# A change to a kernel

A Trainium2 kernel in raw Bass. Each change is traced through the code before it is run; then its result is given, and at the end why.

## The inputs

From the reference program:

~~~python
D_MODEL = 1024
BATCH = 1
SEQ = 256
DEPTH = 1
CTX_LEN = 256
GRID_W = 64
GLA_HEADS = 4
GLA_DK = 128
GLA_DV = 256
GLA_RANK = 16
GLA_TAU = 16.0
GLA_CHUNK = 64
GLA_QK = GLA_HEADS * GLA_DK
GLA_V = GLA_HEADS * GLA_DV
RET_HEADS = 4
RET_DK = 128
RET_DV = 256
RET_CHUNK = 128
RET_QK = RET_HEADS * RET_DK
RET_V = RET_HEADS * RET_DV
ROPE_BASE = 10000.0
N_GROUPS = 4
EXPERTS_PER_GROUP = 8
N_EXPERTS = N_GROUPS * EXPERTS_PER_GROUP
TOP_K = 2
EXPERT_FF = 256
MOE_BLOCK = 128
NORM_EPS = 1e-6
IN_SPLITS = (GLA_QK, GLA_QK, GLA_V, GLA_V, GLA_RANK, GLA_RANK,
             RET_QK, RET_QK, RET_V, RET_V, D_MODEL, D_MODEL)
IN_WIDTH = sum(IN_SPLITS)
HEAD_DIM = 64
ROPE_THETA = 10000.0
EPS = 1e-6
ATTN_SCALE = HEAD_DIM ** -0.5
Q_BLOCK = 128
DSA_HEADS = 8
DSA_Q_RANK = 256
DSA_KV_RANK = 128
IDX_HEADS = 8
IDX_DIM = 64
IDX_SCALE = IDX_HEADS ** -0.5 * IDX_DIM ** -0.5
DSA_TOPK_MAX = 256
NSA_HEADS = 8
NSA_KV_HEADS = 2
NSA_GROUP = NSA_HEADS // NSA_KV_HEADS
CMP_BLOCK = 32
def setup_inputs(seed=0):
    out = dict(first_inputs(seed))
    for name, value in second_inputs(seed + 1).items():
        if name != "x":
            out[name + "_2"] = value
    return out
def setup_inputs(seed=0):
    import zlib
    import numpy as np
    out = dict(_drawn_inputs(seed))
    spreads = {}
    factors = {'b_router_group': 8.0,
     'b_router_expert': 2.759,
     'norm1_g_2': 2.772,
     'dsa_cq_g_2': 3.261,
     'dsa_ckv_g_2': 8.0,
     'idx_k_ln_g_2': 3.867,
     'idx_k_ln_b_2': 4.706,
     'dsa_qn_g_2': 8.0,
     'dsa_kn_g_2': 8.0,
     'nsa_cmp_pe_2': 8.0,
     'nsa_qn_g_2': 8.0,
     'nsa_kn_g_2': 8.0,
     'norm2_g_2': 8.0,
     'mem_norm_g_2': 8.0,
     'xq_norm_g_2': 8.0,
     'xk_norm_g_2': 8.0,
     'norm3_g_2': 9.602}
    for name, (base, spread) in spreads.items():
        noise = np.random.default_rng([zlib.crc32(name.encode()), seed]).standard_normal(out[name].shape)
        drawn = base * np.exp(spread * noise) if base else spread * noise
        out[name] = __import__('jax').numpy.asarray(drawn.astype(out[name].dtype))
    for name, factor in factors.items():
        out[name] = (out[name] * factor).astype(out[name].dtype)
    return out
~~~

## The kernel

This version passes the check below. Parts that the changes do not touch are left out, as marked.

~~~python
import numpy as np
import concourse.bass as bass
from concourse import mybir
from contextlib import ExitStack
F32 = mybir.dt.float32
U32 = mybir.dt.uint32
ALU = mybir.AluOpType
ACT = mybir.ActivationFunctionType
AX = mybir.AxisListType
P = 128
L = 256
NT = L // P
D = 1024
KD = D // P
HEADS, DK, DV = 4, 128, 256
# ... lines 16 to 36 left out
TW = 2048
TC = TW // KD
RING = 6
NB = 4
def const_layout():
# ... lines 42 to 45 left out
    at, where = 0, {}
    for name, n in sizes:
        where[name] = (at, n)
        at += n
    return where, at
def constants():
    where, n = const_layout()
    c = np.zeros((P, n), np.float32)
    def put(name, a):
        at, m = where[name]
# ... lines 56 to 75 left out
    qdec = np.stack([np.exp((t + 1.0) * lgf[:, None]), np.exp((L - t) * lgb[:, None])])
    put("qdec", np.broadcast_to(qdec[None], (P, 2, HEADS, L)))
    kdec = np.stack([np.exp((L - 1.0 - s.T)[:, :, None] * lgf), np.exp(s.T[:, :, None] * lgb)], 1) * DK ** -0.5
    put("kdec", kdec)
# ... lines 80 to 82 left out
    sign = np.where(i % 64 < 32, -1.0, 1.0)[:, None]
# ... lines 84 to 92 left out
    tri = np.where(i[None, :] <= i[:, None], 0.0, -BIG)
    put("causal", np.concatenate([tri, np.zeros((P, P)), tri], 1))
    put("cmask", np.where(end <= s.T[:, :, None], 0.0, -BIG))
# ... lines 96 to 102 left out
    def one(self):
        self.n += 1
        return self.n
# ... lines 106 to 110 left out
def offsets(table):
    at, where = 0, {}
    for name, n in table:
        where[name] = (at, n)
        at += n
# ... lines 116 to 123 stand in the diff
        sums.extend(names)
        freed.append(("sum", len(sums)))
    for j in range(2):
        tile(f"xk{j}")
    tile("xv0")
    sums.extend(["xkT0", "xkT1"])
    freed.append(("xv", 1))
    tile("lr")
    def folded(name):
        sums.extend(f"{name}.{n}" for n in range(4))
    def pair(name):
        pairs[name] = len(freed)
        folded(name)
        freed.extend([(f"{name}.3",)] * 2)
    weighted = iter(range(1, 17))
    def ada(many):
        freed.extend(("ada", ADA_STEPS * next(weighted)) for _ in range(many))
    tile("gq0")
# ... lines 142 to 175 stand in the diff
        pair(name)
    sums.extend(["yt11", "yt10"])
    for j in range(4):
        tile(f"wo{j}")
    sums.extend(["rt", "rank"])
    moe_at, moe_sums = len(freed), len(sums)
    for i in range(1, PAIRS, 2):
        freed.extend([("g", i + 1)] * 2 + [("u", i + 1)] * 2 + [("y", 2 * i + 2)] * 2)
    for j in range(3):
        tile(f"pj{j}")
    sums.extend(["cT0", "cT1"])
    tile("qi0", "qi1", "kvd", "qd0", "qd1")
    tile("pj3")
    sums.append("kb")
    sums.extend(f"hT{n}" for n in TURNS[:2])
    sums.append("hTi")
# ... lines 192 to 195 left out
    sums.append("hTd")
    sums.extend(f"hT{n}" for n in TURNS[2:7])
    sums.append("kcT")
    tile("pj6")
    sums.append(f"hT{TURNS[7]}")
    for p in range(2):
        folded(f"ao{p}")
        freed.extend([(f"ao{p}.3",)] * 2)
    for j in range(2):
        tile(f"xq{j}")
        sums.append(f"xqT{j}")
# ... lines 207 to 210 left out
    for p in range(1, 8):
        pair(f"fp{p}")
    freed.extend(("ffo", j + 1) for j in range(16))
    freed = [f if len(f) == 2 else ("sum", sums.index(f[0]) + 1) for f in freed]
    return sums, freed, pairs, moe_at, moe_sums
SUMS, FREED, PAIR_AT, MOE_AT, MOE_SUMS = plan()
NO = {name: n for n, name in enumerate(SUMS)}
# ... lines 218 to 226 left out
def program(nc, stream, cdram, coldram, rowdram, biasdram, x, ctxt, cvec, wlr_d, wr_d, mem, wukv_d, out):
    where, nconst = const_layout()
# ... lines 229 to 231 left out
    with st:
        def sb(name, shape):
            return st.enter_context(nc.sbuf_tensor(name, shape, F32))
        def sem(name):
            return st.enter_context(nc.semaphore(name))
        ring = sb("ring", [P, RING, TW])
        consts = sb("consts", [P, nconst])
# ... lines 239 to 241 left out
        hTc = sb("hTc", [P, KD * L])
        arena = sb("arena", [P, 26624])
        cv = sb("cv", [P, KD * 2])
        sc = sb("sc", [P, KD * 2])
        rM = sb("rM", [P, 2])
        mod1 = sb("mod1", [P, 32])
        mod2 = sb("mod2", [P, 16])
# ... lines 249 to 273 left out
        def C(name):
            at, n = where[name]
            return consts[:, at:at + n]
# ... lines 277 to 282 left out
        def region(at, *dims):
            n = int(np.prod(dims))
            v = arena[:, at:at + n]
            names = "abcd"[:len(dims)]
            if len(dims) == 1:
                return v
            return v.rearrange("p (%s) -> p %s" % (" ".join(names), " ".join(names)),
                               **{names[k]: dims[k] for k in range(1, len(dims))})
        ident, ones = C("ident"), C("ones")
        hl = hTl[:, :].rearrange("p (k t) -> p k t", k=KD)
        hc = hTc[:, :].rearrange("p (k t) -> p k t", k=KD)
        QK, V, ST, FA, LC, LL, CX, SC, GT = 0, 4096, 8192, 12288, 14336, 16384, 18432, 24576, 25600
# ... lines 295 to 297 left out
        ada_rows = region(QK, 2 * TC)
# ... lines 299 to 302 left out
        ada1 = [hTl[:, :], hTc[:, :], region(V + 2048, TW), region(ST, TW),
                region(LL, TW), region(LL + TW, TW), region(LL + 2 * TW, TW), region(LL + 3 * TW, TW)]
        spt = region(FA, 2, 2, 512)
        la = region(LC, 4, 2, HEADS * DK)
        gq, gk = region(QK, HEADS, L), region(QK + 1024, HEADS, L)
        rqk = region(QK + 2048, HEADS, 2, L)
        gv, rv = region(V, NT, HEADS * DV), region(V + 2048, NT, HEADS * DV)
        sg, sr = region(ST, HEADS, 2, DV), region(ST + 2048, HEADS, 2, DV)
        kd_g, kd_r = region(FA, 2, NT, 512), region(LC, 2, NT, 512)
        fac = [region(FA, 2048), region(LC, 2048)]
        gkc, gvc = region(CX, NT, 512), region(CX + 1024, NT, 1024)
        rkc, rvc = region(CX + 3072, NT, 512), region(CX + 4096, NT, 1024)
        folds_l, folds_c = region(ST, 4, 4, P), region(ST + 2048, 4, 4, P)
        parts_l, parts_c = region(SC, 4, 256), region(GT, 4, 256)
        folds_h, folds_g, folds_r = region(CX, 4, 4, P), region(FA, 4, 4, P), region(LC, 4, 4, P)
        sig = [region(CX + 2048, NT, 512), region(CX + 3072, NT, 512)]
        y2, u2 = region(GT, NT, 512), region(V + 2048, NT, 512)
        og = [hTc[:, :].rearrange("p (h v) -> p h v", h=8), region(CX + 4096, 8, DV)]
        scT = [region(SC, 512), region(SC + 512, 512)]
        gate = [region(GT, NT, DV), region(GT + 512, NT, DV)]
# ... lines 323 to 331 stand in the diff
        xn2 = region(QK, NT, D)
        rout = QK + 2048
# ... lines 334 to 345 left out
        first_rows, second_rows = region(LC + 2560, D), C("qdec").rearrange("p (q n) -> p q n", q=2)
# ... lines 347 to 349 left out
        spare = [hTl[:, :], hTc[:, :], region(SC, TW), region(CX, TW), region(CX + TW, TW), region(CX + 2 * TW, TW)]
# ... lines 351 to 410 left out
        turn_tables = C("decay")[:, 0:1536].rearrange("p (n f i e) -> p n f i e", n=6, f=2, i=NT)
# ... lines 412 to 417 left out
        wsum = [(region(22528, 2, 512), region(23552, 512), region(24064, 512), region(24576, 512)),
                (hTl[:, 0:1024].rearrange("p (k n) -> p k n", k=2), hTl[:, 1024:1536], hTl[:, 1536:2048], hTc[:, 0:512])]
        prod = {1: bank[6], 2: bank[4], 3: bank[0], 4: bank[1], 5: bank[5], 6: bank[7], 7: bank[2]}
        tile_loaded = [sem(f"tile_loaded{k}") for k in range(RING)]
        tables_in, consts_in, x_in, out_done = sem("tables_in"), sem("consts_in"), sem("x_in"), sem("out_done")
# ... lines 423 to 425 left out
        sum_ready, sum_taken = sem("sum_ready"), sem("sum_taken")
        ada_ready, rows_ready, adaT_ready, mod_ready = sem("ada_ready"), sem("rows_ready"), sem("adaT_ready"), sem("mod_ready")
# ... lines 428 to 434 stand in the diff
        la_ready, ctxk_ready = sem("la_ready"), sem("ctxk_ready")
        factors, scores, scores_taken, values, values_taken = (
# ... lines 437 to 450 left out
        main, more = Round("moe_"), Round("more_")
        main.ahead, more.ahead = 0, 2
# ... lines 453 to 456 left out
        raw_ready, raw_act, raw_dve = sem("raw_ready"), sem("raw_act"), sem("raw_dve")
# ... lines 458 to 497 left out
        def _(sp):
# ... lines 499 to 555 left out
            with sp.If(over > 0):
                sp.wait_ge(main.y_ready, 2 * PAIRS)
                with sp.Fori(0, L // CAP - 1) as r:
                    with sp.Fori(0, QUADS) as q:
                        for h in range(2):
                            for s in range(RING):
                                if s < 4:
                                    sp.wait_ge((more.g_done, more.u_done)[s // 2], r * PAIRS + (q * 2 + (h + 1)))
                                else:
                                    sp.wait_ge(more.y_ready, r * (2 * PAIRS) + (q * 4 + (2 * h + 2)))
# ... lines 566 to 568 left out
                sp.wait_ge(more.y_ready, 2 * PAIRS * (L // CAP - 1) + 4)
            for t in range(MOE_AT + MOE_RING, len(FREED)):
                load(t)
            for b, (i, n) in enumerate(((0, 1), (1, 0), (0, 0), (1, 1))):
# ... lines 573 to 577 left out
        def _(pool):
            pool.memset(sc32, 0.0).then_inc(cleared, 1)
            pool.wait_ge(squares, 2)
            pool.wait_ge(raw_ready, 4)
            pool.memset(lrT[64:65, :], 1.0).then_inc(cleared, 1)
# ... lines 583 to 586 left out
            scv = sc[:, :].rearrange("p (k c) -> p k c", c=2)
            ada_at = [t for t, (kind, _) in enumerate(FREED) if kind == "ada"]
            def tile_weighted(n):
                t = ada_at[n]
                pool.wait_ge(tile_loaded[t % RING], 16 * (t // RING + 1))
                w = ring[:, t % RING, :]
                for k in range(KD):
                    wk = w[:, TC * k:TC * k + TC]
                    pool.tensor_scalar(wk, wk, scv[:, k, 0:1], ones[:, 0:1], ALU.mult, ALU.mult).then_inc(ada_step, 1)
                pool.wait_ge(ada_step, ADA_STEPS * n + KD)
                pool.tensor_tensor(w[:, 0:1024], w[:, 0:1024], w[:, 1024:2048], ALU.add).then_inc(ada_step, 1)
                pool.wait_ge(ada_step, ADA_STEPS * n + KD + 1)
                pool.tensor_tensor(w[:, 0:512], w[:, 0:512], w[:, 512:1024], ALU.add).then_inc(ada_step, 1)
# ... lines 600 to 620 stand in the diff
            for n, gain in enumerate(("nsa_qn", "dsa_qn", "dsa_kn", "kn_slc", "kn_win", None)):
                for f, half, table, own in ((0, 0, c2, 0), (0, 1, c2, 1), (1, 0, n2, 1), (1, 1, s2, 0)):
                    d = turn_tables[:, n, f, :, 32 * half:32 * half + 32]
# ... lines 624 to 644 left out
        def _(act):
            step = Count()
            act.dma_start(consts[:, 0:P], cdram[:, 0:P]).then_inc(tables_in, 16)
            act.dma_start(cv[:, :], cvec).then_inc(cv_in, 16)
            taken = Count()
            def take(name):
                assert NO[name] == taken.n, (name, SUMS[taken.n])
                act.wait_ge(sum_ready, NO[name] + 1)
                return bank[NO[name] % NB]
            def copy(name, dst, func=ACT.Copy, scale=1.0, two=256):
                b = take(name)
                act.activation(dst, b[:, :].rearrange("p (a b) -> p a b", b=two), func, scale=scale).then_inc(sum_taken, 1)
                taken.one()
            def turn_scaled(name, dst, k, gain):
                b = take(name)
                for n in range(2):
                    act.activation(dst[:, 2 * k + n, :], b[:, 256 * n:256 * n + 256], ACT.Copy,
# ... lines 662 to 675 left out
            for k in (0, 2):
                act.wait_ge(raw_ready, k + 1)
                for n in range(2):
                    ins = act.activation(mT2[:, 2 * k + n, :], bank[4 + k][:, 256 * n:256 * n + 256], ACT.Copy,
# ... lines 680 to 682 left out
            act.activation(sc[:, :], cv[:, :], ACT.Silu).then_inc(sc_ready, 1)
            act.wait_ge(cleared, 1)
            act.activation(sc32[:, :, 0:2], cv[:, :].rearrange("p (k c) -> p k c", c=2), ACT.Silu).then_inc(sc_ready, 1)
# ... lines 686 to 689 left out
            def copy_rows(name, dst, r):
                b = take(name)
                for i in range(NT):
                    ins = act.activation(dst[:, i, :], b[:, 256 * i:256 * i + 256], ACT.Copy, scale=r[:, i:i + 1])
                ins.then_inc(sum_taken, 1)
                taken.one()
            act.wait_ge(r_ready, 1)
            for j in range(2):
                copy_rows(f"xk{j}", kx[:, :, TC * j:TC * j + TC], rM)
# ... lines 699 to 701 left out
            act.activation(ada_rows[:, 0:256], bank[4][:, 0:256], ACT.Copy).then_inc(rows_ready, 1)
# ... lines 703 to 707 left out
            act.activation(rt[:, 0:4], ms[:, 0:4], ACT.Sqrt).then_inc(roots, 1)
            copy_rows("xv0", vx[:, :, 0:TC], rM)
            for k in range(2):
# ... lines 711 to 717 stand in the diff
                for c, h in ((1, hc), (0, hl)):
                    ins = act.activation(h[:, k, :], bank[(X_AT + k) % NB][:, 256 * (1 - c):256 * (1 - c) + 256], ACT.Identity,
                                         bias=mod1[:, 2 * k + c:2 * k + c + 1],
# ... lines 721 to 723 left out
            for i in range(NT):
                ins = act.activation(vx[:, i, TC:2 * TC], bank[7][:, 256 * i:256 * i + 256], ACT.Copy, scale=rM[:, i:i + 1])
            b = take("lr")
            act.activation(lrT[0:64, 0:256], b[0:64, 0:256], ACT.Copy).then_inc(sum_taken, 1)
            taken.one()
            def folded(name, parts, firsts, between=None):
                at, part, _ = folded_at(name)
                act.wait_ge(sum_taken, at)
                for n in range(3):
# ... lines 733 to 735 left out
                    for c, (p, first) in enumerate(zip(parts, firsts)):
# ... lines 737 to 739 left out
                        ins = act.activation((p[:, 0, :], p[:, 1, :], first)[n], b, ACT.Copy)
                    ins.then_inc(part_taken, 1)
                for _ in range(4):
                    taken.one()
# ... lines 744 to 757 left out
            folded("gk", [parts_l, parts_c], [head_block(gk)(0, 0), gkc[:, 0, 0:256]])
            for p in range(2):
                folded(f"gv{p}", [parts_l, parts_c], [v[:, 0, 512 * p:512 * p + 256] for v in (gv, gvc)])
            act.wait_ge(la_ready, 8)
            act.wait_ge(sum_taken, taken.n)
            for d in range(2):
                for s in range(2):
                    b = take(f"e{d}{s}")
                    act.activation(kd_g[:, d, s, :], b[:, :], ACT.Exp, scale=-1.0 / TAU).then_inc(sum_taken, 1)
                    taken.one()
            folded("rk", [parts_l, parts_c], [head_block(rqk[:, :, 1, :])(0, 0), rkc[:, 0, 0:256]])
            for p in range(2):
# ... lines 770 to 775 stand in the diff
                copy(f"sr{h}", sr[:, h, :, :])
            def decays(h):
                b = take(f"fac{h}")
                B = b[:, :].rearrange("p (d t) -> p d t", d=2)
                f = fac[h % 2].rearrange("p (d s) -> p d s", d=2)
# ... lines 781 to 783 left out
                act.activation(m[:, 0, :, 0:2], B[:, :, 63:256:128], ACT.Copy, scale=1.0 / TAU).then_inc(act_step, 1)
                step.one()
                act.activation(m[:, 0, 0, 2:3], B[:, 0, 127:128], ACT.Copy, scale=1.0 / TAU).then_inc(act_step, 1)
                step.one()
                act.activation(m[:, 0, 1, 2:3], B[:, 1, 128:129], ACT.Copy, scale=1.0 / TAU).then_inc(act_step, 1)
                act.wait_ge(act_step, step.one())
                act.activation(m[:, 1, :, :], m[:, 0, :, :], ACT.Copy, scale=-1.0).then_inc(act_step, 1)
                act.wait_ge(act_step, step.one())
                for d in range(2):
# ... lines 793 to 810 left out
                    else:
                        last.then_inc(sum_taken, 1)
                        taken.one()
            def turned(i):
                act.wait_ge(values, i - 1)
                copy(f"fac{i}", fac[i % 2][:, 0:512].rearrange("p (a b) -> p a b", a=2))
            decays(0)
            copy("gate0", gate[0], func=ACT.Silu)
            for i in range(8):
# ... lines 820 to 823 left out
                if i < 7:
                    if i >= 1:
                        act.wait_ge(values_taken, i)
                    copy(f"gate{i + 1}", gate[(i + 1) % 2], func=ACT.Silu)
                else:
# ... lines 829 to 839 stand in the diff
                for h in ((0, 1, 2, 3), (4, 5, 6, 7))[n - 1]:
                    act.activation(og[1][:, h, :], og[1][:, h, :], ACT.Copy, scale=hvv[:, h, 1:2]).then_inc(head_root, 1)
            def gates_of(branch, p, between=None):
                s = sig[branch]
                folded(("mg", "mr")[branch] + str(p), [parts_l], [s[:, 0, 0:256]], between)
                act.wait_ge(sum_taken, taken.n)
                if (branch, p) == (0, 1):
                    for a in (1, 0):
                        copy(f"yt0{a}", yT[:, 2 * a:2 * a + 2, :])
                    for q, name in enumerate(("g2a", "g2b")):
                        act.wait_ge(gbc_ready, q + 1)
                        b = take(name)
                        act.activation(tmp[q], b[:, :], ACT.Copy).then_inc(sum_taken, 1)
                        taken.one()
                act.activation(s, s, ACT.Sigmoid).then_inc(sig_ready, 1)
            gates_of(0, 0, later_rows_scaled)
            for q, name in enumerate(("g1a", "g1b")):
                b = take(name)
                act.activation(tmp[q], b[:, :], ACT.Copy).then_inc(sum_taken, 1)
                taken.one()
            for k in range(8):
                if k < 4:
                    b = take(f"ot{k}")
                    act.activation(oT[:, 2 * k, :], b[:, 0:256], ACT.Copy, scale=col("gla_norm", 0)).then_inc(act_step, 1)
                    step.one()
                    act.activation(oT[:, 2 * k + 1, :], b[:, 256:512], ACT.Copy, scale=col("gla_norm", 1)).then_inc(sum_taken, 1)
                    taken.one()
                else:
                    copy(f"ot{k}", oT[:, 2 * k:2 * k + 2, :])
            b = take("rc")
            act.activation(rowc[:, :], b[:, 0:36], ACT.Copy).then_inc(sum_taken, 1)
            taken.one()
# ... lines 872 to 877 left out
            act.wait_ge(sum_taken, taken.n)
# ... lines 879 to 883 left out
            def raw_turned(phase, k, dst, gain):
                act.wait_ge(raw_ready, RAW[phase][0] + k + 1)
                act.activation(dst[:, 2 * k, :], bank[4 + 2 * (k % 2)][:, 0:256], ACT.Copy, scale=gain).then_inc(raw_act, 1)
# ... lines 887 to 902 left out
            act.activation(h2T[:, 7, :], bank[7][:, 0:256], ACT.Copy, scale=mod2[:, 15:16]).then_inc(raw_act, 1)
# ... lines 904 to 906 left out
            for i in range(NT):
                act.activation(xn2[:, i, :], hlat[:, i, :], ACT.Copy, scale=r0[:, i:i + 1]).then_inc(xn_ready, 1)
# ... lines 909 to 914 left out
            def experts(R, r):
                fills = KD * OCTS
                def gathered(o, k):
                    act.wait_ge(R.xg_ready, r * fills + (KD * o + k + 1))
                    act.activation(gathered_rows(o, k).rearrange("p (e j c) -> p j e c", e=8, j=NT),
                                   gather_bank(o, k)[:, :].rearrange("p (j e c) -> p j e c", e=8, j=NT),
                                   ACT.Identity, bias=mod2[:, k:k + 1], scale=mod2[:, 8 + k:9 + k]).then_inc(R.xg_taken, 1)
                for k in range(KD):
                    gathered(0, k)
                for n in range(PAIRS):
# ... lines 925 to 931 left out
                    act.activation(hT_PT[n % 2], bank[3][:, 0:384], ACT.Copy).then_inc(R.t_taken, 1)
# ... lines 933 to 938 left out
            with act.If(over > 0):
                with act.Fori(0, L // CAP - 1) as r:
                    experts(more, r)
                act.wait_ge(more.added, 2 * (L // CAP - 1) + 1)
# ... lines 943 to 950 left out
            for n in range(2):
                act.wait_ge(main.added, n + 1)
                for i in range(NT):
                    act.activation(hlat[:, i, 512 * n:512 * n + 512], acc[2 * i + n][:, :], ACT.Copy).then_inc(u_act, 1)
# ... lines 955 to 980 left out
            act.wait_ge(sum_taken, taken.n)
# ... lines 982 to 995 left out
            act.activation(cT[:, 2, :], b[:, 0:256], ACT.Copy, scale=col("ckv_g", 0)).then_inc(sum_taken, 1)
# ... lines 997 to 1003 left out
            act.activation(R[:, :, 16, :], bv[:, :, 0:HD], ACT.Copy).then_inc(act_step, 1)
            step.one()
            act.activation(VD, bv[:, :, HD:2 * HD], ACT.Copy).then_inc(sum_taken, 1)
# ... lines 1007 to 1012 left out
            act.wait_ge(sum_taken, taken.n)
# ... lines 1014 to 1019 left out
            def turned_key(name, q):
                b = take(name)
                act.activation(RT(q), b[:, 0:256], ACT.Copy).then_inc(sum_taken, 1)
# ... lines 1023 to 1034 left out
            act.wait_ge(sum_taken, taken.n)
# ... lines 1036 to 1040 left out
            def query_squares(n):
                act.wait_ge(sum_taken, taken.n)
# ... lines 1043 to 1045 left out
            for kv, dst in (("ck", KC), ("cv", VC)):
                for g in range(2):
                    b = take(f"{kv}{g}")
                    act.activation(dst[0:NCMP, g, :], b[0:NCMP, 0:HD], ACT.Copy).then_inc(sum_taken, 1)
# ... lines 1050 to 1067 left out
            def pair_turned(m):
                for half in range(2):
# ... lines 1070 to 1072 left out
                    act.activation(pT[m % 2][:, half, :], bank[2 + half][:, 0:384], ACT.Copy).then_inc(pt_taken, 1)
            def compressed_turned(n):
                for c in range(2):
                    act.wait_ge(pt_ready, 2 * (6 + 2 * n) + c + 1)
                    act.activation(PCT[0:NCMP, 8 * n + 4 * c:8 * n + 4 * c + 4, :],
                                   bank[2 + c][0:NCMP, :].rearrange("p (a b) -> p a b", a=4), ACT.Copy).then_inc(pt_taken, 1)
            def out_copied(k):
                act.activation(oT2[:, k:k + 2, :], bank[k // 2 % 2][:, :].rearrange("p (a b) -> p a b", a=2),
                               ACT.Copy).then_inc(o_read, 1)
# ... lines 1082 to 1085 left out
            act.activation(kcT[:, :, 0:NCMP], b[:, 0:32].rearrange("p (g n) -> p g n", g=2)[:, :, 0:NCMP],
                           ACT.Copy).then_inc(sum_taken, 1)
# ... lines 1088 to 1147 left out
            def query_turned(m):
# ... lines 1149 to 1151 left out
                act.activation(xPT[m % 2], bank[(NO["xp00"] + 2 + m % 2) % NB][:, :], ACT.Copy).then_inc(pt_taken, 1)
# ... lines 1153 to 1190 left out
        def _(pe):
            t = Count()
            done = Count()
            def tile():
                n = t.n
                pe.wait_ge(tile_loaded[n % RING], 16 * (n // RING + 1))
                t.one()
                return ring[:, n % RING, :].rearrange("p (k n) -> p k n", k=KD)
# ... lines 1199 to 1282 left out
            def columns_summed(name, at):
                b = fresh(name)
                pe.wait_ge(ada_step, ADA_STEPS * (at + 4))
                for k in range(KD):
                    mm = pe.matmul(b[:, k:k + 1], ada_sum(at + k // 2)[:, 128 * (k % 2):128 * (k % 2) + 128], ones[:, 0:1],
                                   start=True, stop=True, skip_group_check=True)
                mm.then_inc(sum_ready, 1)
            def rows_summed(name, at):
                b = fresh(name)
                pe.wait_ge(ada_step, ADA_STEPS * (at + 2))
# ... lines 1293 to 1295 left out
            def pool_tiles(many):
                for _ in range(many):
                    t.one()
# ... lines 1299 to 1329 left out
            pe.wait_ge(sc_ready, 2)
# ... lines 1331 to 1360 left out
            pe.wait_ge(cleared, 2)
            pe.wait_ge(sum_taken, NO["lr"] + 1)
            latents, context = (hl, folds_l), (hc, folds_c)
            for g in range(2):
# ... lines 1365 to 1369 left out
                    pe.matmul(bank[4 + n][:, :], lrT[0:65, 128 * (i % 2):128 * (i % 2) + 128],
                              own[0:65, 512 * d:512 * d + 512], start=True, stop=True).then_inc(z_ready, 1)
# ... lines 1372 to 1381 stand in the diff
                    b = fresh(f"e{d}{s}")
                    tri = after if d == 0 else before
                    other = 1 - s
                    cross = (d == 0 and s == 0) or (d == 1 and s == 1)
                    mm = pe.matmul(b[:, :], tri, la[:, s, d, :], start=True, stop=not cross)
                    if cross:
# ... lines 1388 to 1398 stand in the diff
                    b = fresh(f"{name}{h}")
                    for d in range(2):
# ... lines 1401 to 1404 left out
            cum = consts[:, where["upper"][0]:where["upper"][0] + 3 * P]
            def before_factors(i):
                b = fresh(f"fac{i}")
# ... lines 1408 to 1413 left out
                else:
                    mm = pe.matmul(b[:, :], C("perm"), rqk[:, i - HEADS, :, :], start=True, stop=True)
# ... lines 1416 to 1422 stand in the diff
                if i >= 1:
                    pe.wait_ge(scores_taken, i)
                if i < HEADS:
# ... lines 1426 to 1433 left out
                    states, v, h = sg, gv, i
                else:
# ... lines 1436 to 1439 left out
                    states, v, h = sr, rv, i - HEADS
                mm.then_inc(scores, 1)
# ... lines 1442 to 1448 stand in the diff
                for j in range(NT):
                    o = O[i % 2][:, 256 * j:256 * j + 256]
                    c = slice(128 * j, 128 * j + 128)
                    for s in range(NT):
                        pe.matmul(o, scT[i % 2][:, 256 * s + 128 * j:256 * s + 128 * j + 128],
                                  v[:, s, 256 * h:256 * h + 256], start=(s == 0), stop=False)
# ... lines 1455 to 1464 stand in the diff
                b = fresh(f"ot{k}")
                pe.wait_ge(og_ready, k + 1)
# ... lines 1467 to 1476 left out
            for k in range(KD):
                mm = pe.matmul(b[:, 0:36], mod2[:, k:k + 1].to_broadcast([P, P]), wrv[:, k, :],
# ... lines 1479 to 1489 stand in the diff
                pe.wait_ge(y_done, n + 1)
                turn(f"yt0{a}", y2, a)
# ... lines 1492 to 1499 left out
            for j in range(2):
                begun.append((fresh(f"wo{j}"), tile()))
                for c in range(2):
                    token_chunk(*begun[j], yT, c)
            for n, a in enumerate((1, 0)):
# ... lines 1505 to 1970 left out
        def _(dve):
# ... lines 1972 to 2057 left out
            def blocks_summed(name, parts, dsts, between=None):
# ... lines 2059 to 2089 left out
                for c, (p, dst) in enumerate(zip(parts, dsts)):
# ... lines 2091 to 2117 left out
            weights_fold("gk", *ring_tiles(PAIR_AT["gk"]))
            gates_added(1)
            blocks_summed("gk", [parts_l, parts_c], [head_block(gk), block_of(gkc, 0)])
            for p in range(2):
                folded(f"gv{p}", ring_tiles(PAIR_AT[f"gv{p}"]), [parts_l, parts_c], [block_of(gv, 512 * p), block_of(gvc, 512 * p)])
            for d in range(2):
# ... lines 2124 to 2130 stand in the diff
            for d in range(2):
                for s in range(2):
                    dve.tensor_tensor(kd_r[:, d, s, :].rearrange("p (h k) -> p h k", h=HEADS),
                                      rkc[:, s, :].rearrange("p (h k) -> p h k", h=HEADS),
                                      kdec[:, d, s, :].unsqueeze(2).broadcast_to([P, HEADS, DK]),
                                      ALU.mult).then_inc(ctxk_ready, 1)
            for p in range(2):
                folded(f"rv{p}", ring_tiles(PAIR_AT[f"rv{p}"]), [parts_l, parts_c], [block_of(rv, 512 * p), block_of(rvc, 512 * p)])
            folded("rq", ring_tiles(PAIR_AT["rq"]), [parts_l], [head_block(rqk[:, :, 0, :])])
            def gla_factors(h):
                dve.wait_ge(sum_taken, NO[f"fac{h}"] + 1)
                F = fac[h % 2].rearrange("p (d s) -> p d s", d=2)
                q2 = gq[:, h, :].unsqueeze(1).broadcast_to([P, 2, L])
                k2 = gk[:, h, :].unsqueeze(1).broadcast_to([P, 2, L])
# ... lines 2145 to 2147 left out
                for d in range(2):
# ... lines 2149 to 2151 left out
                    last = dve.tensor_tensor(F[:, d, 896:1024], F[:, d, 896:1024], gk[:, h, near:near + 128], ALU.mult)
# ... lines 2153 to 2155 left out
                    else:
                        last.then_inc(factors, 1)
            def ret_factors(i):
# ... lines 2159 to 2164 stand in the diff
                dve.wait_ge(sum_taken, NO[f"fac{i}"] + 1)
                dve.tensor_tensor(rqk[:, h, :, :], rqk[:, h, :, :], cs, ALU.mult).then_inc(dve_step, 1)
                step.one()
# ... lines 2168 to 2171 left out
                dve.tensor_tensor(f[:, 512:768], f[:, 0:256], qdec[:, 0, h, :], ALU.mult).then_inc(dve_step, 1)
                step.one()
                dve.tensor_tensor(f[:, 768:1024], f[:, 0:256], qdec[:, 1, h, :], ALU.mult).then_inc(factors, 1)
            mvv = mv[:, :].rearrange("p (h i c) -> p h i c", h=8, i=NT)
            gla_factors(0)
            def decayed(i):
# ... lines 2178 to 2180 left out
                dve.tensor_tensor(scT[i % 2], X[:, :], C("decay")[:, 512 * h:512 * h + 512], ALU.mult).then_inc(scores_taken, 1)
            for i in range(8):
                if i < HEADS:
# ... lines 2184 to 2189 left out
                    up = C("upper").bitcast(U32)
# ... lines 2191 to 2200 left out
                dve.wait_ge(sum_taken, NO[f"gate{i}"] + 1)
# ... lines 2202 to 2260 left out
                    folded("mg1", branch_tiles("mg1"), [parts_l], [block_of(sig[0], 0)])
# ... lines 2262 to 2314 left out
            dve.tensor_scalar(h2T[:, 6, :], bank[6][:, 0:256], mod2[:, 14:15], None, ALU.mult).then_inc(raw_dve, 1)
# ... lines 2316 to 2426 left out
            with dve.If(over > 0):
                dve.wait_ge(main.added, 2)
                dve.memset(sil, 0.0).then_inc(more.added, 1)
                with dve.Fori(0, L // CAP - 1) as r:
                    experts(more, r, False)
                dve.wait_ge(more.added, 2 * (L // CAP - 1) + 1)
# ... lines 2433 to 2871 left out
def column_tile(w, at, width=TC):
    t = np.zeros((P, KD, TC), w.dtype)
    t[:, :, :width] = w[:, at:at + width].reshape(KD, P, width).transpose(1, 0, 2)
    return t.reshape(P, TW)
def row_tile(w, at):
    return w[at:at + 256].reshape(2, P, 1024).transpose(1, 0, 2).reshape(P, TW)
def stream_of(a):
    ada, win = a["w_ada"][0], a["w_in"][0]
    weighted = iter(column_tile(ada, 256 * n) for n in (*range(12, 20), *range(8, 12), *range(20, 24)))
    def ada_tiles(many):
        return [next(weighted) for _ in range(many)]
    s = [column_tile(a["w_xk_2"][0], 256 * j) for j in range(2)]
# ... lines 2884 to 2897 stand in the diff
            s += [cut(a[name][0, 2 * i + e], 0) for e in range(2)]
    win2 = np.zeros((D, 1792), np.float32)
    at = 0
# ... lines 2901 to 2903 left out
    s += [column_tile(win2, 256 * j) for j in range(3)]
    s.append(row_tile(np.concatenate([a["w_dsa_uq_2"][0], a["w_idx_q_2"][0]], 1), 0))
    s += [column_tile(win2, 256 * j) for j in range(3, 5)]
    for kv in range(2):
        w = a["w_nsa_cmp_2"][0, kv].transpose(1, 0, 2).reshape(HD, TW)
        s.append(np.concatenate([w, w], 0))
    s += [column_tile(win2, 256 * j) for j in range(5, 7)]
    s += [column_tile(a["w_out_2"][0], 256 * j) for j in range(4)]
    s += [column_tile(a["w_xq_2"][0], 256 * j) for j in range(2)]
    for j in range(2):
        s.append(a["w_xo_2"][0][:, 512 * j:512 * j + 512].reshape(4, P, 512).transpose(1, 0, 2).reshape(P, TW))
    s += [column_tile(a["w_ff_in_2"][0], 256 * j) for j in range(16)]
    s += [row_tile(a["w_ff_out_2"][0], 256 * j) for j in range(16)]
    assert len(s) == ADA_AT
    s += [column_tile(ada, 256 * n) for n in range(8)]
# ... lines 2919 to 2957 left out
~~~

## The check

Each version is built for the chip and then run in the instruction-level simulator with its race detector on. The run must end, and the outputs must be finite and agree with the reference within bounds. A version can fail by a data race, a semaphore race, a deadlock, NaN or inf, wrong values, a read of memory that it has not written, or a refusal by the build. The simulator fills memory that was never written with NaN and refuses most reads of bytes that still belong to an earlier tile. The race detector takes semaphore waits and drains, with what follows from them, as order. Queue order serves between TensorE's matmuls and transposes, except in the row-tile case below; on another engine it does not order a compute instruction's write after an earlier compute instruction's read, whatever the distance. It also counts as data races, when nothing orders them, two engines on one PSUM bank and 32-partition quadrant, reads included; two matmuls from different row tiles of one tiling mode into one bank and quadrant; and two Pool instructions in which different Q7 cores both read or both write the same 16 partitions, the cores being counted from each operand's start partition. A wait on an engine's compute instruction covers its earlier compute instructions. Most reads of SBUF or PSUM bytes last written under another tensor's name are refused, padding included.

## Change 1, to the kernel above

~~~diff
--- before.py
+++ after.py
@@ -116,8 +116,7 @@
     return where, at
 ADA_STEPS = KD + 3
 TURNS = (4, 5, 7, 8, 2, 0, 1, 3)
-ADA_BEHIND = (1, 1, 1, 2, 1, 1, 2, 1)
-SHIFTS_AT = {4: "sh", 7: "sc"}
+ADA_BEHIND = {"gk": 1, "gv0": 1, "gv1": 2, "rk": 1, "rv0": 2, "rv1": 1, "rq": 1, "gate": 1}
 def plan():
     sums, freed, pairs = [], [], {}
     def tile(*names):
@@ -142,34 +141,26 @@
     tile("gq1")
     for name in ("gk", "gv0", "gv1"):
         pair(name)
+        ada(ADA_BEHIND[name])
     sums.extend(f"e{d}{s}" for d in range(2) for s in range(2))
-    for name in ("rk", "rv0", "rv1"):
+    for name in ("rk", "rv0", "rv1", "rq"):
         pair(name)
-    ada(2)
-    pair("rq")
-    ada(1)
+        ada(ADA_BEHIND[name])
+    sums.extend(["sh", "sc"])
     sums.extend(f"sg{h}" for h in range(HEADS))
     sums.extend(f"sr{h}" for h in range(HEADS))
     sums.append("fac0")
     tile("gate0")
-    ada(ADA_BEHIND[0])
-    for i in range(8):
-        if i < 7:
-            sums.append(f"fac{i + 1}")
-            tile(f"gate{i + 1}")
-            ada(ADA_BEHIND[i + 1])
-        if i in SHIFTS_AT:
-            sums.append(SHIFTS_AT[i])
+    ada(1)
+    for i in range(7):
+        sums.append(f"fac{i + 1}")
+        tile(f"gate{i + 1}")
+        ada(ADA_BEHIND["gate"] * (i < 6))
     pair("mg0")
-    ada(1)
     sums.extend(["g1a", "g1b"])
     sums.extend(f"ot{k}" for k in range(8))
     sums.append("rc")
-    pair("mr0")
-    ada(1)
-    pair("bg0")
-    ada(1)
-    for name in ("br0", "mg1"):
+    for name in ("mr0", "bg0", "br0", "mg1"):
         pair(name)
     sums.extend(["yt01", "yt00", "g2a", "g2b"])
     for name in ("mr1", "bg1", "br1"):
@@ -323,9 +314,9 @@
         oT = region(QK, 16, L)
         g1bc, g2bc = region(V, D), region(V + 1024, D)
         def ada_sum(n):
-            if n < 3:
-                return hTc[:, TC * (7 - n):TC * (8 - n)]
-            return region(CX + 2048 + TC * (n - 3) if n < 8 else LL + TC * (n - 8), TC)
+            if n < 8:
+                return C("qdec")[:, TC * n:TC * n + TC]
+            return region(CX + 3072 + TC * (n - 8) if n < 12 else LL + TC * (n - 12), TC)
         tmp = [region(V + 3072, 512), region(V + 3584, 512)]
         yT = region(ST, KD, L)
         hlat = region(ST + 2048, NT, D)
@@ -428,7 +419,7 @@
         ada_in, xv_ready = [sem("ada_low_in"), sem("ada_high_in")], sem("xv_ready")
         x_ready, x_act, x_dve = sem("x_ready"), sem("x_act"), sem("x_dve")
         own_in, r_ready = sem("own_in"), sem("r_ready")
-        sc_ready, ada_step = sem("sc_ready"), sem("ada_step")
+        sc_ready, ada_step, qdec_in = sem("sc_ready"), sem("ada_step"), sem("qdec_in")
         squares, means, roots, normed = sem("squares"), sem("means"), sem("roots"), sem("normed")
         cleared = sem("cleared")
         z_ready, z_read, z_taken = sem("z_ready"), sem("z_read"), sem("z_taken")
@@ -600,21 +591,21 @@
                 pool.wait_ge(ada_step, ADA_STEPS * n + KD + 2)
                 pool.tensor_tensor(ada_sum(n), w[:, 0:256], w[:, 256:512], ALU.add).then_inc(ada_step, 1)
             pool.wait_ge(sc_ready, 2)
-            pool.wait_ge(consts_in, 16)
-            pool.wait_ge(sum_ready, NO["rv1.3"] + 1)
-            for n in range(3):
+            pool.wait_ge(consts_in, 32)
+            for n in range(8):
                 tile_weighted(n)
-            pool.wait_ge(sum_ready, NO["sr3"] + 1)
-            for n in range(3, 8):
+            pool.wait_ge(ctxk_ready, 8)
+            tile_weighted(8)
+            pool.wait_ge(sum_ready, NO["sc"] + 1)
+            pool.dma_start(C("qdec"), cdram[:, where["qdec"][0]:where["kdec"][0]]).then_inc(qdec_in, 16)
+            for n in range(9, 12):
                 tile_weighted(n)
             pool.wait_ge(sum_ready, NO["fac3"] + 1)
-            for n in range(8, 13):
+            for n in range(12, 16):
                 tile_weighted(n)
             pool.wait_ge(values, 8)
             pool.dma_start(hlat, x.rearrange("b (i p) d -> p (b i) d", p=P)).then_inc(reload_in, 16)
             pool.dma_start(region(V, 2048), biasdram[0:2048].partition_broadcast(P)).then_inc(bias_in, 16)
-            for n in range(13, 16):
-                tile_weighted(n)
             pool.wait_ge(y_done, 2)
             pool.wait_ge(rows_in, 16)
             c2, s2, n2 = (C(name).rearrange("p (i e) -> p i e", i=NT) for name in ("cos2", "sin2", "nsin2"))
@@ -711,7 +702,9 @@
                 copy(f"xkT{k}", kxT[:, 2 * k:2 * k + 2, :], scale=col("xk_g", 0))
             act.wait_ge(ada_ready, 2)
             act.activation(ada_rows[:, 256:512], bank[5][:, 0:256], ACT.Copy).then_inc(rows_ready, 1)
-            act.dma_start(consts[:, P:], cdram[:, P:]).then_inc(consts_in, 16)
+            qdec_at, kdec_at = where["qdec"][0], where["kdec"][0]
+            act.dma_start(consts[:, P:qdec_at], cdram[:, P:qdec_at]).then_inc(consts_in, 16)
+            act.dma_start(consts[:, kdec_at:], cdram[:, kdec_at:]).then_inc(consts_in, 16)
             act.wait_ge(mod_ready, 2)
             for k in range(0, KD, 2):
                 act.wait_ge(x_ready, k + 1)
@@ -770,6 +763,11 @@
                 folded(f"rv{p}", [parts_l, parts_c], [v[:, 0, 512 * p:512 * p + 256] for v in (rv, rvc)])
             folded("rq", [parts_l], [head_block(rqk[:, :, 0, :])(0, 0)])
             act.wait_ge(sum_taken, taken.n)
+            act.wait_ge(sum_taken, NO["sh"])
+            for q, name in enumerate(("sh", "sc")):
+                b = take(name)
+                act.activation(mod2[:, KD * q:KD * q + KD], b[:, 0:KD], ACT.Copy).then_inc(sum_taken, 1)
+                taken.one()
             for h in range(HEADS):
                 copy(f"sg{h}", sg[:, h, :, :])
             for h in range(HEADS):
@@ -829,11 +827,6 @@
                     preload(ACT.Sqrt)
                     act.wait_ge(head_var, 1)
                     act.activation(hr[:, :], hv[:, :], ACT.Sqrt).then_inc(head_root, 1)
-                if i in SHIFTS_AT:
-                    b = take(SHIFTS_AT[i])
-                    q = tuple(SHIFTS_AT).index(i)
-                    act.activation(mod2[:, KD * q:KD * q + KD], b[:, 0:KD], ACT.Copy).then_inc(sum_taken, 1)
-                    taken.one()
             hvv = hv[:, :].rearrange("p (h i) -> p h i", h=8)
             def later_rows_scaled(n):
                 act.wait_ge(head_var, 2)
@@ -1372,10 +1365,12 @@
                 feature_rows(f"gq{g}", tile(), hl)
             pe.wait_ge(z_taken, 8)
             folded("gk", tile(), tile(), [latents, context], features=True)
+            pool_tiles(ADA_BEHIND["gk"])
             for p in range(2):
                 folded(f"gv{p}", tile(), tile(), [latents, context])
+                pool_tiles(ADA_BEHIND[f"gv{p}"])
             pe.wait_ge(la_ready, 8)
-            pe.wait_ge(consts_in, 16)
+            pe.wait_ge(consts_in, 32)
             after, before = C("after"), C("before")
             for d in range(2):
                 for s in range(2):
@@ -1388,11 +1383,14 @@
                         mm = pe.matmul(b[:, :], ones, la[:, other, d, :], start=False, stop=True)
                     mm.then_inc(sum_ready, 1)
             folded("rk", tile(), tile(), [latents, context], features=True)
+            pool_tiles(ADA_BEHIND["rk"])
             for p in range(2):
                 folded(f"rv{p}", tile(), tile(), [latents, context])
-            pool_tiles(2)
+                pool_tiles(ADA_BEHIND[f"rv{p}"])
             folded("rq", tile(), tile(), [latents], features=True)
-            pool_tiles(1)
+            pool_tiles(ADA_BEHIND["rq"])
+            columns_summed("sh", 0)
+            columns_summed("sc", 4)
             for name, kd, v, n in (("sg", kd_g, gvc, 4), ("sr", kd_r, rvc, 8)):
                 pe.wait_ge(ctxk_ready, n)
                 for h in range(HEADS):
@@ -1416,7 +1414,7 @@
                 mm.then_inc(sum_ready, 1)
             before_factors(0)
             token_rows("gate0", tile(), hl)
-            pool_tiles(ADA_BEHIND[0])
+            pool_tiles(ADA_BEHIND["gate"])
             for i in range(8):
                 f = fac[i % 2]
                 pe.wait_ge(factors, i + 1)
@@ -1442,7 +1440,7 @@
                 if i < 7:
                     before_factors(i + 1)
                     token_rows(f"gate{i + 1}", tile(), hl)
-                    pool_tiles(ADA_BEHIND[i + 1])
+                    pool_tiles(ADA_BEHIND["gate"] * (i < 6))
                 pe.wait_ge(scores_taken, i + 1)
                 if i >= 2:
                     pe.wait_ge(values_taken, i - 1)
@@ -1455,10 +1453,7 @@
                     for d in range(2):
                         mm = pe.matmul(o, qs[d][:, c], states[:, h, d, :], start=False, stop=(d == 1))
                 mm.then_inc(values, 1)
-                if i in SHIFTS_AT:
-                    columns_summed(SHIFTS_AT[i], 4 * tuple(SHIFTS_AT).index(i))
             folded("mg0", tile(), tile(), [(hl, folds_h)])
-            pool_tiles(1)
             rows_summed("g1a", 8)
             rows_summed("g1b", 10)
             for k in range(8):
@@ -1479,11 +1474,9 @@
                                start=(k == 0), stop=(k == KD - 1))
             mm.then_inc(sum_ready, 1)
             folded("mr0", tile(), tile(), [(hl, folds_h)])
-            pool_tiles(1)
             pe.wait_ge(sum_taken, NO["ot7"] + 1)
             branch_g, branch_r = (oT[:, 0:8, :], folds_g), (oT[:, 8:16, :], folds_r)
             folded("bg0", tile(), tile(), [branch_g])
-            pool_tiles(1)
             folded("br0", tile(), tile(), [branch_r])
             folded("mg1", tile(), tile(), [(hl, folds_h)])
             for n, a in enumerate((1, 0)):
@@ -2124,7 +2117,7 @@
                 for s in range(2):
                     dve.wait_ge(sum_taken, NO[f"e{d}{s}"] + 1)
                     dve.tensor_tensor(kd_g[:, d, s, :], kd_g[:, d, s, :], gkc[:, s, :], ALU.mult).then_inc(ctxk_ready, 1)
-            dve.wait_ge(consts_in, 16)
+            dve.wait_ge(consts_in, 32)
             folded("rk", ring_tiles(PAIR_AT["rk"]), [parts_l, parts_c], [head_block(rqk[:, :, 1, :]), block_of(rkc, 0)])
             dve.wait_ge(sum_taken, NO["rk.3"] + 1)
             kdec = C("kdec").rearrange("p (d s h) -> p d s h", d=2, s=2)
@@ -2159,6 +2152,7 @@
                 h = i - HEADS
                 f = fac[i % 2]
                 qdec = C("qdec").rearrange("p (d h t) -> p d h t", d=2, h=HEADS)
+                dve.wait_ge(qdec_in, 16)
                 cs = C("cosf").unsqueeze(1).broadcast_to([P, 2, L])
                 sn = C("sinf").unsqueeze(1).broadcast_to([P, 2, L])
                 f2 = f[:, 0:512].rearrange("p (a b) -> p a b", a=2)
@@ -2884,14 +2878,14 @@
     s += [column_tile(a["w_xv_2"][0], 256 * j) for j in range(2)]
     s.append(column_tile(win, 3072, 32))
     gqa, gka, gva, gga, rqa, rka, rva, rga, mga = 0, 512, 1024, 2048, 3104, 3616, 4128, 5152, 6176
-    for at, n, more in ((gqa, 2, 0), (gka, 2, 0), (gva, 4, 0), (rka, 2, 0), (rva, 4, 2), (rqa, 2, 1)):
-        s += [column_tile(win, at + 256 * j) for j in range(n)] + ada_tiles(more)
+    for at, name in ((gqa, 0), (gka, "gk"), (gva, "gv0"), (gva + 512, "gv1"), (rka, "rk"), (rva, "rv0"), (rva + 512, "rv1"), (rqa, "rq")):
+        s += [column_tile(win, at + 256 * j) for j in range(2)] + ada_tiles(ADA_BEHIND[name] if name else 0)
     gate_tiles = [column_tile(win, gga + 256 * i if i < 4 else rga + 256 * (i - 4)) for i in range(8)]
     for i in range(8):
-        s += [gate_tiles[i]] + ada_tiles(ADA_BEHIND[i])
+        s += [gate_tiles[i]] + ada_tiles(ADA_BEHIND["gate"] * (i < 7))
     for p in range(2):
-        for w, at, more in ((win, mga, 1), (win, mga + 1024, 1), (a["w_branch_gla"][0], 0, 1), (a["w_branch_ret"][0], 0, 0)):
-            s += [column_tile(w, at + 512 * p + 256 * j) for j in range(2)] + ada_tiles(more if p == 0 else 0)
+        for w, at in ((win, mga), (win, mga + 1024), (a["w_branch_gla"][0], 0), (a["w_branch_ret"][0], 0)):
+            s += [column_tile(w, at + 512 * p + 256 * j) for j in range(2)]
     s += [column_tile(a["w_out"][0], 256 * j) for j in range(4)]
     for i in range(PAIRS):
         for name, cut in (("w_expert_gate", column_tile), ("w_expert_up", column_tile), ("w_expert_down", row_tile)):
~~~

### Trace

1. Hunks in order.
- Constants: `ADA_BEHIND` becomes a dict; `SHIFTS_AT` goes.
- `plan()`: ada tiles move behind gk..rq and gates 0 to 6; `sh`, `sc` enter `sums` before `sg0`.
- `ada_sum`: n<8 in `C("qdec")`, n 8..11 at CX+3072, n 12..15 at LL.
- New semaphore `qdec_in`.
- Pool: waits `consts_in` 32, `ctxk_ready` 8, `sum_ready` of `sc`; new DMA into `qdec`; the rv1.3 and sr3 waits go.
- ACT: the consts DMA splits in two around `qdec`, both on `consts_in`.
- ACT: the `mod2` copies move before `sg0`; the old block goes.
- PE: `pool_tiles` counts move, `consts_in` 32, `columns_summed` before `sg`.
- DVE: `consts_in` 32; `qdec_in` wait in `ret_factors`.
- `stream_of`: tile order.

2. Do the three tile orders agree? The dict gives gk 1, gv0 1, gv1 2, rk 1, rv0 2, rv1 1, rq 1, which is 9. Gate0 adds 1, and `i < 6` adds gates 1 to 6, which is 6. The new total is 16. The old total was 2+1+10+3 = 16, and `weighted` holds 16 values, so the unprinted plan lines add none. PE skips the same counts at the same places. The stream uses `i < 7` over gates 0..7, giving 7, after 9 from the pairs. `gqa` carries the name 0 and gets no tile. `gva` and `gva + 512` give the same four columns as before. The stream's n=0..7 are ada columns 12..19, read by `columns_summed("sh", 0)` and `("sc", 4)`, as the old `4 * index` did. The orders match.

3. Size of `qdec`: (2, 4, 256) is 2048 floats, and 8 × TC = 2048, so n=7 ends at the last column. The Pool DMA source is `where["qdec"][0]:where["kdec"][0]`; the layout list is left out, and the puts stand in the order qdec, kdec. Pool writes SBUF only, and PE reads `ada_sum` as a [128,128] stationary operand in SBUF, both legal.

4. `consts_in`: two DMAs add 16 each. The Trainium skill, "DMA: Bandwidth & Descriptors", warns that two DMAs in flight on one semaphore let a partial count pass before either has landed. The three printed waits, on Pool, PE and DVE, all become 32, the full total, which only both completions meet. Whether lines left out wait on `consts_in` cannot be seen.

5. Is `qdec` written before each read? Pool writes block n with `pool.tensor_tensor(ada_sum(n), ...)`. PE waits `ada_step >= 11 * (at + 4)`: 44 for `sh`, 88 for `sc`. The reload DMA follows `pool.wait_ge(sum_ready, NO["sc"] + 1)`. That increment sits on the last `sc` matmul, and "TensorE: Matmul & The Clock Gate" states that matmuls end in program order, so all sixteen reads are complete. The Pool writes precede them through `ada_step` 88. DVE reads `qdec` after `dve.wait_ge(qdec_in, 16)`. All accesses use the name `consts`. The later `second_rows` use of `qdec` has its lines left out; in the old version it had to follow the same DVE reads, which now follow the reload.

6. Deadlock over the ring? Number the tiles from gk0 as 0: gk 0,1; a0 2; gv0 3,4; a1 5; gv1 6,7; a2 8; a3 9; rk 10,11; a4 12; rv0 13,14; a5 15; a6 16; rv1 17,18; a7 19; rq 20,21; a8 22; gate0 23; a9 24; gate1 25; a10 26; gate2 27; a11 28; gate3 29; a12 30; gate4 31; a13 32; gate5 33; a14 34; gate6 35; a15 36; gate7 37. With RING = 6, tile t needs tile t−6 freed.
- Pool starts after `consts_in` 32. ACT issues those DMAs before its `mod_ready` wait, before the gk work, so a0 is not held by a later tile.
- a0..a7 carry no other wait. Tile 19 needs rv0.3, which PE produces before `sh`.
- a8 waits `ctxk_ready` 8, which DVE reaches after `rk.3` is taken; that needs tiles up to 11.
- a9 to a11 wait for `sc`, which needs a7 and rq (20, 21 need 14 and 15). Tile 30 is the first to need a9.
- a12 waits for `fac3`. PE issues `before_factors(3)` at i=2, before gate3; it needs gate2 (27 needs 21). The first tile needing a12 is 36. Gate7 needs gate4.
- `qdec_in`: the DMA is issued after a8 and `sc`, neither of which depends on `ret_factors`.
No cycle forms.

7. ACT's moved copies: `take` asserts the order sh, sc, sg0, which the plan gives. `act.wait_ge(sum_taken, NO["sh"])` repeats the line above it. The two copies write disjoint columns of `mod2`. Banks follow `NO % 4` through `fresh`, whose body is left out. Moving two names shifts sg0..fac5 by two and fac6, gate6, fac7, gate7 by one; names after the old `sc` keep their numbers. The printed readers of `mod2` come after `g1a`, later than before relative to the write. The removed ACT block held only `take` waits.

8. n=8 writes arena columns CX+3072 = 21504 to 21760, which is `rkc[:, 0, 0:256]`. Its writer is ACT's `folded("rk")` first part; DVE's `blocks_summed` writes the rest of `rkc`. Its readers are the four `kd_r` multiplies, which make increments 5 to 8 of `ctxk_ready`. All eight increments are on DVE instructions, and a wait on an engine's compute instruction covers its earlier compute instructions, so the wait for 8 covers the reads and DVE's writes. ACT's write is covered by DVE's `sum_taken` wait on `NO["rk.3"] + 1`. n=9..11 fill 21760 to 22528, the rest of `rkc`, stopping where `rvc` and `og[1]` begin at CX+4096. The sr3 wait can go, since PE's `sr` matmuls read `kd_r` and `rvc`, not `rkc`.

9. Does a later user overwrite n=8..11 too early? `sig[1]` is the same range, CX+3072 for 1024 columns. ACT first writes it in `gates_of(1, 0)`, after `take("g1a")` and `take("g1b")`. Those sums come from `rows_summed` at 8 and 10, which wait `ada_step` 110 and 132. So the Pool writes and PE reads precede the write of `sig[1]`. `sig[0]` at CX+2048 and `folds_h` at CX to CX+2048 lie below the range. Old n=7 lay at CX+2048+1024, the same bytes as new n=8.

10. n=12..15 write LL to LL+1024 (16384 to 17408) after `fac3`. The old version wrote n=8..12 at LL to LL+1280 behind the same wait, so earlier readers of these bytes are ordered by that line. Later writers: `first_rows` is `region(LC + 2560, D)`, 16896 to 17920, overlapping n=14, 15 (16896 to 17408). In the old version n=10..13 lay in that range and n=12, 13 at 17408 to 17920 were read by `g2a`, with n=14, 15 at 17920 onward read by `g2b`. The write of `first_rows` is in lines left out. If it waited only for `g2a`, new n=14, 15, read by `g2b`, would be exposed. Pool itself waits `y_done` 2 and `rows_in` much later. The printed lines do not decide this.

11. Pool neighbours: tiles 13..15 now precede the `values` 8 wait. They write ring slots and LL, while the two DMAs write `hlat` and `region(V, 2048)`. Each `tile_weighted` has its own `tile_loaded` and `ada_step` waits, and all operands start at partition 0. `hTc` is no longer written by Pool, so the rv1.3 wait guarded nothing that remains. `sc` is read after `sc_ready` 2.

12. No printed line shows a fault. The riskiest new access is the DMA over `qdec` after PE's reads, closed by `pool.wait_ge(sum_ready, NO["sc"] + 1)` and `dve.wait_ge(qdec_in, 16)`. Open points rest on unseen lines: a remaining partial wait on `consts_in` would be a semaphore race, and the `first_rows` overlap would be a data race. The forecast is a pass.

Verdict before the run: it passes the check (chance of passing: 66 in 100).

### Result

The version failed with a data race.

~~~text
RaceCondition: Serialization hazard (Pool instruction with Q7 core 0 writing SBUF partitions 64-79 then Pool instruction with Q7 core 4 writing SBUF partitions 64-79): the earlier instruction is Pool instruction #6 and engine Pool is only synchronized with Pool instructions through #5 when the current instruction issues; two Q7 cores both reading, or both writing, the same 16 SBUF partitions at the same time can corrupt data and hang the Pool engine (seen on trn2 hardware). Make the Pool engine wait for the earlier instruction's completion before it issues the current one.
Earlier instruction:
I-593 :  PL Memset wait:S[raw_ready]>=4 out=[dt.float32@arena_set+1705984:[[26624, 1], [1, 512]]] mode=Const constant=1065353216  update:S[cleared]++1
Current instruction:
I-601 :  PL TensorScalarPtr wait:S[tile_loaded3]>=32 out=[dt.float32@ring_set+6144:[[12288, 128], [1, 256]]] in=[dt.float32@ring_set+6144:[[12288, 128], [1, 256]], dt.float32@sc_set:[[16, 128], [1, 1]], dt.float32@consts_set+384:[[6290, 128], [1, 1]]] op0=AluOpType.mult reverse0=False op1=AluOpType.mult reverse1=False apply_transpose=False is_tensor_scalar_addr=False is_scalar_tensor_tensor=False is_tensor_tensor_scan=False negate_second_output=False  update:S[ada_step]++1
~~~

## Trying a fix

The earlier instruction, I-593, is `pool.memset(lrT[64:65, :], 1.0)`: its offset 1705984 is 64 × 26624 + 2048, so it starts at partition 64, and its core 0 takes partitions 64-79. The current one, I-601, is a `tensor_scalar` of `tile_weighted` over all 128 partitions from 0, where core 4 takes 64-79; `tile_loaded3` at 32 is its tile. Before the change, Pool waited for `sum_ready` of `rv1.3`, which PE raises after `pe.wait_ge(cleared, 2)`, so the memset was complete. The change removed that wait. `sc_ready` 2 follows only `cleared` 1, and `consts_in` 32 follows DMAs, so neither covers the memset. A repair can make Pool wait for the memset's own increment, the second of `cleared`, before tile 0. Restoring `rv1.3` would hold back the early tiles. No other printed Pool compute instruction starts off partition 0.

~~~diff
--- before.py
+++ after.py
@@ -592,4 +592,5 @@
                 pool.tensor_tensor(ada_sum(n), w[:, 0:256], w[:, 256:512], ALU.add).then_inc(ada_step, 1)
             pool.wait_ge(sc_ready, 2)
+            pool.wait_ge(cleared, 2)
             pool.wait_ge(consts_in, 32)
             for n in range(8):
~~~

The two printed memsets raise `cleared` to 2 in Pool's own order, so the new wait ends only after I-593 and needs nothing later. It adds no increment, no space and no cycle, and the early tiles stay early. What can still fail is a fault that this one hid: a left-out write of `first_rows` over n=14 and 15, or a left-out partial wait on `consts_in`. A pass is more likely than not. Chance of passing: 80 in 100.

The patched version passed the check.

The pass confirms that order after the memset was all the checker still missed. `pool.wait_ge(cleared, 2)` cures the fault, though the patched version was not run on a chip. It gives up only an overlap of the memset with the first `tile_weighted`, which is the hazard itself, and keeps the whole change. The left-out lines that the forecast guessed at raised no report. No second place to mend is printed.

## Why change 1 failed

The deciding rule comes from the message and the check's description: the Q7 cores count from each operand's start partition, and two Pool instructions in which different cores both read, or both write, one group of 16 partitions need a wait between them for the earlier one's completion, even on different bytes. Here both write.

Both instructions stand in the passing kernel, where the `rv1.3` wait protected them through PE's wait on `cleared`.

This kernel was not run on a chip. The message reports possible corruption and hangs, seen on trn2.

The trace in hindsight. Step 11 went wrong: "`hTc` is no longer written by Pool, so the rv1.3 wait guarded nothing that remains." It assumed that the wait ordered only its own buffer and did not list what else followed from it. "All operands start at partition 0" covered `tile_weighted` alone; the memset on `lrT[64:65, :]`, printed earlier on the same queue, was never visited. Step 12's "No printed line shows a fault" is false for the same reason: both Pool instructions and the removed wait are printed.

The printed `pe.wait_ge(cleared, 2)`, ACT's wait for `cleared` 1 and the check's Q7 rule would have shown that the removed wait carried the order.

Step 7 has a slip: `gate5` also shifts by two, since the old `sh` followed it. Step 8 has another: of the four `kd_r` multiplies only the two with `s` = 0 read `rkc[:, 0, 0:256]`. Neither slip changes the order found.

The open points of steps 4 and 10 (`consts_in`, `first_rows`) stand unchanged in the patched version, where the checker raised neither.

To carry over. When a change removes or loosens a wait on the Pool queue, list the earlier Pool instructions whose completion followed from it through other engines. Check especially pairs of reads and pairs of writes whose operands start at different partitions and share a group of 16 partitions that falls to different cores, such as this memset from partition 64 and a write over all 128 partitions.
